# A change to a kernel

A Trainium2 kernel in raw Bass. Each change is traced through the code before it is run; then its result is given, and at the end why.

## The inputs

From the reference program:

~~~python
D_MODEL = 1024
BATCH = 1
SEQ = 256
DEPTH = 2
GRID_W = 64
N_MEM = 256
HEAD_DIM = 64
N_MIX_HEADS = D_MODEL // HEAD_DIM
ML_HEADS = (3 * N_MIX_HEADS) // 8
NA_HEADS = (N_MIX_HEADS - ML_HEADS) // 2
GLA_HEADS = N_MIX_HEADS - ML_HEADS - NA_HEADS
ML_DIM = ML_HEADS * HEAD_DIM
NA_DIM = NA_HEADS * HEAD_DIM
GLA_DK = HEAD_DIM // 2
GLA_KDIM = GLA_HEADS * GLA_DK
GLA_VDIM = GLA_HEADS * HEAD_DIM
D_MIX = ML_DIM + NA_DIM + GLA_VDIM
GLA_RANK = 16
GLA_TAU = 16.0
NA_KH_MAX = 8
NA_KW = 16
ML_CHUNK = 128
GLA_CHUNK = 64
X_HEADS = 4
X_HEAD_DIM = D_MODEL // X_HEADS
D_FF = ((8 * D_MODEL // 3 + 127) // 128) * 128
EPS = 1e-6
IN_SIZES = (ML_DIM, ML_DIM, ML_DIM, ML_DIM, 4 * ML_HEADS,
            NA_DIM, NA_DIM, NA_DIM,
            GLA_KDIM, GLA_KDIM, GLA_VDIM, GLA_VDIM, 2 * GLA_RANK)
IN_COLS = sum(IN_SIZES)
kernel_name = 'hybrid_mlstm_natten_gla_encoder'
~~~

The reference program's inputs, by name, type and shape:

~~~text
x: float32 [1, 256, 1024]
mem: float32 [1, 256, 1024]
mix_norm_g: float32 [2, 1024]
w_in: float32 [2, 1024, 3512]
ml_conv_w: float32 [2, 3, 768]
ml_conv_b: float32 [2, 768]
ml_gate_b: float32 [2, 4, 6]
ml_norm_g: float32 [2, 384]
na_rpb: float32 [2, 5, 15, 31]
gla_a_w2: float32 [2, 2, 16, 160]
gla_a_b: float32 [2, 2, 160]
gla_norm_g: float32 [2, 320]
w_out: float32 [2, 1024, 1024]
xattn_norm_g: float32 [2, 1024]
mem_norm_g: float32 [2, 1024]
w_xq: float32 [2, 1024, 1024]
w_xk: float32 [2, 1024, 1024]
w_xv: float32 [2, 1024, 1024]
w_xo: float32 [2, 1024, 1024]
ffn_norm_g: float32 [2, 1024]
w_up: float32 [2, 1024, 5632]
ffn_conv_w: float32 [2, 3, 2816]
ffn_conv_b: float32 [2, 2816]
w_down: float32 [2, 2816, 1024]
final_norm_g: float32 [1024]
~~~

## The kernel

This version passes the check below. Parts that the changes do not touch are left out, as marked.

~~~python
from contextlib import ExitStack
import concourse.bass as bass
from concourse import mybir
F32 = mybir.dt.float32
F32R = mybir.dt.float32r
ALU = mybir.AluOpType
ACT = mybir.ActivationFunctionType
AX = mybir.AxisListType
P = 128
DM, T, DEPTH = 1024, 256, 2
GW, DH = 64, 64
MLH, NAH, GLH = 6, 5, 5
# ... lines 13 to 18 stand in the diff
NP = FF // 256
EPS = 1e-6
NEG = -1e30
# ... lines 22 to 25 left out
C_GK = C_GQ + GK
C_GV = C_GK + GK
# ... lines 28 to 87 left out
def layer_events(l):
    j = []
    def job(name, bank, unit=None, at=l):
        j.append(((at, name), bank, unit and (at, unit)))
# ... lines 92 to 100 left out
        job("xk1", 0, "xk1")
    job("gq", 1, "gq")
    job("mix", 6, "mix")
# ... lines 104 to 111 stand in the diff
        for i in range(4):
            job(f"mt_{i}", i)
    tm("v", (7, 6))
# ... lines 115 to 126 left out
    for h in range(NAH + 2):
# ... lines 128 to 136 left out
            tm("gg", (7, 6))
        for i in NA_FILL[l][h]:
            if i % 2:
# ... lines 140 to 146 stand in the diff
    used("xv0a")
    job("xv0_0", 0)
    for i in range(4):
        job(f"go{i}", 2 + i)
# ... lines 151 to 181 left out
for _l in range(1, DEPTH):
# ... lines 183 to 186 left out
XATTN = (("xq", 0), ("xq", 1), ("xq", 2), ("xs", 0), ("xs", 1), ("xq_begun", 3), ("xs", 2), ("xq", 3), ("xt", 0), ("xt", 1),
         ("xt", 2), ("xs", 3), ("xo_", 0), ("xo_", 1), ("xt", 3), ("xo_", 2), ("xo_", 3))
# ... lines 189 to 195 stand in the diff
    s += ["v0", "v1"]
    for h in range(MLH):
        v += [f"mlb{h}", f"mls{h}"]
# ... lines 199 to 203 left out
    for h in range(NAH + 2):
# ... lines 205 to 208 left out
        s += [f"xk{i // 2}" for i in NA_FILL[l][h] if i % 2]
        if h < NAH and h % 2 == 0:
            v += [f"nas{n}" for n in range(h, min(h + 2, NAH))]
# ... lines 212 to 218 stand in the diff
    s += ["xs0", "xs1", "xs2", "xs3"]
    v += ["xq0", "xq1", "xq2", "xq3", "xt0", "xt1", "xt2", "xt3"]
    v += ["xw00", "xw01", "xw10", "xw11"]
    s = [(l, n) for n in s]
    s += [(l + 1, "xk0")] if l + 1 < DEPTH else []
# ... lines 224 to 232 left out
DRAIN = {}
for _e, _names in zip("AD", ([x for l in range(DEPTH) for x in layer_drains(l)[i]] for i in range(2))):
    for _i, _n in enumerate(_names):
        DRAIN[_n] = (_e, _i + 1)
# ... lines 237 to 247 left out
R_CW, R_CB, R_GB = 40, 58, 64
# ... lines 249 to 254 left out
def build(nc, a, out):
    with ExitStack() as ctx:
        def sb(name, shape, dt=F32):
            return ctx.enter_context(nc.sbuf_tensor(name, shape, dt))
        def sem(name):
            return ctx.enter_context(nc.semaphore(name))
# ... lines 261 to 269 left out
        gsplit = sb("gsplit", [P, T], F32R)
        ones = sb("ones", [P, T])
        mlm = sb("mlm", [P, 2, T])
# ... lines 273 to 279 stand in the diff
        with ExitStack() as early:
            xql = early.enter_context(nc.sbuf_tensor("xql", [P, KT * T + HALF], F32R))
        with ExitStack() as early:
            early.enter_context(nc.sbuf_tensor("queries_keys", [P, 6 * T], F32))
# ... lines 284 to 287 left out
        with ExitStack() as mixer:
# ... lines 289 to 291 left out
            gv = mixer.enter_context(nc.sbuf_tensor("gv", [P, TT, GV], F32))
# ... lines 293 to 298 left out
        gq = sb("gq", [P, 2, T])
        gk = sb("gk", [P, 2, T])
        gaT = sb("gaT", [P, T])
# ... lines 302 to 306 left out
        gsb = sb("gsb", [24, T])
# ... lines 308 to 318 left out
        perm = sb("perm", [24, 2, 64])
# ... lines 320 to 352 left out
        gI, gF, gE, gB, gA = (carve(T, at=3072 + i * T)[0:64, :] for i in range(5))
        hraw = carve(TT, 2, MLH, DH + 1, at=4352)
        zs = carve(4, T)
# ... lines 356 to 358 left out
        b2 = carve(4, T)
        b4 = carve(4, T)
        b3 = carve(4, T)
        ktx = carve(2, TT, P)
        kty = carve(2, TT, 32)
        at = carve(GLH, 2, TT, LG)
# ... lines 365 to 372 left out
        mtm = xk[:].rearrange("p a b -> p (a b)").rearrange("p (t c) -> p t c", t=TT)
# ... lines 374 to 392 left out
        te_done = sem("te_done")
        mix_lo_ready = sem("mix_lo_ready")
        squared = sem("squared")
        drained = {"A": sem("drained_act"), "D": sem("drained_dve")}
        const_ready = sem("const_ready")
        tok_in = [sem(f"tok_in{t}") for t in range(TT)]
        mem_in = sem("mem_in")
        prm_in = sem("prm_in")
        gate_in = sem("gate_in")
# ... lines 402 to 407 left out
        xlo_ready = drained["L"] = sem("xlo_ready")
# ... lines 409 to 424 left out
        zb_ready = sem("zb_ready")
        zl_ready = sem("zl_ready")
# ... lines 427 to 432 stand in the diff
        xk_hi_ready = sem("xk_hi_ready")
        xk_lo_ready = sem("xk_lo_ready")
# ... lines 435 to 448 left out
        def is_filled(eng, l, name):
            eng.wait_ge(te_done, DONE[l, name])
        def is_used(eng, l, unit):
            eng.wait_ge(te_done, USED[l, unit])
        def is_drained(eng, l, name):
            e, i = DRAIN[l, name]
            eng.wait_ge(drained[e], i)
# ... lines 456 to 473 left out
        def _(sp):
            for t in range(TT):
                sp.dma_start(h[:, t, :], a["x"][t * P:(t + 1) * P, :]).then_inc(tok_in[t], 16)
            def load(gu):
                if gu >= RING:
                    sp.wait_ge(lo_done, gu - RING + 1)
                (l, _), m, k0, nk, cols = UNITS[gu]
                dst = raw[:, gu % RING, 0:SIZE[gu]].rearrange("p (k n) -> p k n", k=nk)
                if m == "w_few":
                    sp.dma_start(dst, a[m][l, cols[0][0] // P]).then_inc(landed[gu % RING], 16)
# ... lines 484 to 486 left out
                for c, n in cols:
                    sp.dma_start(dst[:, :, o:o + n], src[:, c:c + n].rearrange("(k p) n -> p k n", p=P)).then_inc(landed[gu % RING], 16)
                    o += n
            def load_gates(l):
# ... lines 491 to 498 stand in the diff
                    sp.dma_start(pcols[:], a["params"]).then_inc(prm_in, 16)
                if name == "nqk4" and l == 0:
                    sp.wait_ge(const_ready, 3)
                    load_gates(0)
                    for t in range(TT):
                        sp.dma_start(mtm[:, t, :], a["mem"][t * P:(t + 1) * P, :]).then_inc(mem_in, 16)
                if name == "nq":
                    if l:
                        sp.wait_ge(mixed_ready, l)
                    for half in range(2):
                        for hh in range(NAH):
                            off = (hh * 15 + 5 - half) * 31 - 48
                            v = a["na_rpb"][l:l + 1]
# ... lines 512 to 518 stand in the diff
            lo_is(sp, DEPTH - 1, "mem", KT - 1)
            hi_is(sp, DEPTH - 1, "mem", KT - 1)
            sp.dma_start(gfin, bass.AP(a["final_norm_g"].tensor, 0, [[0, P], [1, DM]])).then_inc(gfin_in, 16)
            for t, n, by, count in ((0, 0, 0, 1), (0, 1, 0, 2), (1, 1, 1, 1)):
                c = slice(512 * n, 512 * n + 512)
                sp.wait_ge(fin_ready[by], count)
                sp.dma_start(out[t * P:(t + 1) * P, c], tmb[:, t, c]).then_inc(stored, 16)
            sp.wait_ge(stored, 16 * 2 * TT)
        @block.gpsimd
        def _(pool):
# ... lines 529 to 557 left out
            for half in range(2):
                q = slice(64 * half, 64 * half + 64)
                sel(glm[q, 0], ALU.is_ge, 0.0, 0, [[0, TT], [1, LG]], -1)
                sel(glm[q, 1], ALU.is_ge, 0.0, 0, [[0, TT], [-1, LG]], 1)
                sel(win[q, 0:48], ALU.is_ge, NEG, -63 + 8, [[1, 48]], 1)
                sel(win[q, 16:64], ALU.is_ge, NEG, 63 + 7 - 16, [[-1, 48]], -1)
            sel(bdm[:], ALU.is_ge, 0.0, 0, [[-32, 4], [0, DH]], 1)
# ... lines 565 to 570 stand in the diff
            pe.wait_ge(const_ready, 2)
            def keep_clock(n, bank):
                for _ in range(n):
                    mm(bank[:, 0:P], ident[:], ident[:], start=True, stop=True)
            keep_clock(12, ps[BANK[0, "qk0"]])
            turns = [0]
            for l in range(DEPTH):
                def bank(name, *shape):
                    return bank_of(l, name, *shape)
                def free(name, at=l):
                    prev = before(at, name)
                    if prev:
                        is_drained(pe, *prev)
# ... lines 584 to 594 left out
                def fm_blocks(name, group, blocks, fresh=False, at=l, stepped=False):
# ... lines 596 to 610 left out
                    if blocks[-1][2] == KT and blocks[-1][0] == WCOLS[UNIT[u]] // P - 1:
                        last.then_inc(te_done, 1)
                def fm_alternating(name, group, fresh, ks=range(KT)):
# ... lines 614 to 625 left out
                    if ks[-1] == KT - 1:
                        last.then_inc(te_done, 1)
                def fm_unit(name, group, fresh=False, stepped=False):
                    fm_blocks(name, group, [(f, 0, KT) for f in range(WCOLS[UNIT[l, name]] // P)], fresh, stepped=stepped)
                def input_is(group, kk):
                    if group == "mx" and kk in NA_K:
                        is_drained(pe, l, f"nao{kk - 3}")
                    if group != "mx" or kk in MIXED_K:
                        lo_is(pe, l, group, kk)
                def tm_half(unit, half, names, n, group, fresh=False, tokens=(0, 1), ks=range(4), first=0, ends=3):
                    have((l, unit + half))
                    hi, lo = weights((l, unit + half), 4)
                    for t in tokens:
# ... lines 639 to 649 left out
                        if (half == "b" or t == TT - 1) and k == ends:
                            last.then_inc(te_done, 1)
                def tm_alternating(unit, names, n, group, fresh):
# ... lines 653 to 663 left out
                    last.then_inc(te_done, 1)
# ... lines 665 to 672 left out
                def turn_tokens(group, t):
                    turns[0] += 1
                    pe.wait_ge(xn_ready, turns[0])
                    for i in range(4):
                        for k in (i, i + 4):
                            last = nc.tensor.transpose(turned_bank(l, group, k)[:, t * P:(t + 1) * P], tmb[:, t, k * P:(k + 1) * P], ident[:])
                        if t == TT - 1:
                            last.then_inc(te_done, 1)
# ... lines 681 to 690 left out
                fm_unit("gq", "n1", True)
                fm_unit("mix", "n1")
                fm_unit("qk0", "n1")
                fm_unit("nqk4", "n1")
# ... lines 695 to 710 stand in the diff
                    pe.wait_ge(memn_ready, TT)
                    for i in range(4):
                        free(f"mt_{i}")
                        for kk in range(2):
                            for t in range(TT):
                                k = 2 * i + kk
                                last = nc.tensor.transpose(bank(f"mt_{i}", 2, T)[:, kk, t * P:(t + 1) * P],
                                                           mtm[:, t, k * P:(k + 1) * P], ident[:])
                        last.then_inc(te_done, 1)
# ... lines 720 to 725 left out
                last.then_inc(te_done, 1)
                def decay_rows(hh):
# ... lines 728 to 732 left out
                    last.then_inc(te_done, 1)
                def ml_output(g):
                    is_drained(pe, l, f"mls{g}")
# ... lines 736 to 742 left out
                    last.then_inc(te_done, 1)
                for hh in range(MLH + 1):
# ... lines 745 to 750 left out
                    if hh < MLH and hh % 2 == 0:
# ... lines 752 to 754 left out
                        for jt in range(TT):
                            for x in range(2):
# ... lines 757 to 759 left out
                                if jt:
                                    last.then_inc(te_done, 1)
                    if hh < MLH:
                        fill(ML_FILL[hh])
                is_drained(pe, l, "nk")
                for hh in range(NAH + 2):
                    if hh in NA_OUT:
                        p = NA_OUT.index(hh)
                        is_drained(pe, l, f"nat{NA_PAIRS[p][-1]}")
# ... lines 769 to 774 left out
                        last.then_inc(te_done, 1)
                    if 1 <= hh <= NAH:
# ... lines 777 to 782 left out
                        last.then_inc(te_done, 1)
                    if hh < NAH and hh % 2 == 0:
                        both = range(hh, min(hh + 2, NAH))
                        for n in both:
                            free(f"nas{n}")
                        for t in range(TT):
                            for n in both:
                                r, j = slice(64 * (n % 2), 64 * (n % 2) + 64), n // 2
                                last = mm(bank(f"nas{n}", TT, T)[:, t, :], naq[r, j, t * P:(t + 1) * P], nak[r, j, :], start=True, stop=True)
                                if t == TT - 1:
                                    last.then_inc(te_done, 1)
# ... lines 794 to 803 left out
                free("kt0")
                free("kt1")
# ... lines 806 to 808 left out
                last.then_inc(te_done, 1)
                for d in range(2):
                    for t in range(TT):
                        last = nc.tensor.transpose(bank("kt1", 4, P)[:, 2 * d + t, 0:32], b4[0:32, d * 2 + 1, t * P:(t + 1) * P], ident[0:32, 0:32])
# ... lines 813 to 827 stand in the diff
                def rows(c):
                    return slice(64 * (c % 2), 64 * (c % 2) + 64)
                def cols(c):
                    return slice(c * LG, c * LG + LG)
                def kv_wide(i, n, d, c):
                    return mm(bank(f"kv{i}", 2, T)[:, n, :], ktx[rows(c), d, c // 2, :], gv[rows(c), c // 2, 0:256],
                              start=True, stop=True, skip_group_check=True)
                kv_wide(0, 0, 0, 0)
                kv_wide(1, 0, 0, 1)
                kv_wide(0, 1, 0, 2).then_inc(te_done, 1)
                kv_wide(1, 1, 1, 3).then_inc(te_done, 1)
                kv_wide(2, 0, 1, 2)
                kv_wide(3, 0, 1, 1)
                for n in range(3):
                    for i, (d, c) in ((2, ((0, 0), (0, 2), (1, 2))[n]), (3, ((0, 1), (1, 3), (1, 1))[n])):
                        last = mm(bank(f"kv{i}")[0:32, 256 + n * 64:320 + n * 64], kty[rows(c), d, c // 2, :], gv[rows(c), c // 2, 256:320],
                                  start=True, stop=True, skip_group_check=True)
                        if n == 2:
                            last.then_inc(te_done, 1)
# ... lines 847 to 853 stand in the diff
                carried = [(d, c, c if d == 0 else NCH - 1 - c) for d in range(2) for c in ((1, 2, 3), (0, 1, 2))[d]]
                begun = set()
                for d, c, n in carried:
                    mm(bank(f"go{c}")[rows(c), 0:256], b2[:, 2 * d, cols(c)], st[:, d, n - 1, 0:256],
                       start=c not in begun, stop=False, skip_group_check=True)
                    begun.add(c)
# ... lines 860 to 872 stand in the diff
                pe.wait_ge(mixed_ready, l + 1)
                for i in range(4):
                    free(f"mx_{i}")
# ... lines 876 to 880 left out
                    last.then_inc(te_done, 1)
# ... lines 882 to 892 left out
                for kind, hh in XATTN:
# ... lines 894 to 899 left out
                    elif kind == "xs":
                        pe.wait_ge(xk_lo_ready, 2 * l + hh // 2 + 1)
                        is_drained(pe, l, f"xq{hh}")
# ... lines 903 to 914 left out
                    else:
                        pe.wait_ge(xv_lo_ready, TT * (l + 1))
                        is_drained(pe, l, f"xt{hh}")
# ... lines 918 to 923 left out
                    last.then_inc(te_done, 1)
# ... lines 925 to 964 left out
        def _(act):
# ... lines 966 to 971 left out
            def drain(ins):
                ins.then_inc(drained["A"], 1)
            def table(f):
                A(spare[:, :], eps[:, :], f)
            def square(t, n, junk=tmb):
# ... lines 977 to 980 left out
                else:
                    A(rt[:, t:t + 1], ss[:, t, 1:2], ACT.Sqrt, scale=1.0 / DM, bias=ss[:, t, 0:1]).then_inc(rstd_ready, 1)
            def square_all(src, t):
                link(A(tmb[:, t, :], src[:, t, :], ACT.Square, accum_out=ss[:, t, 0:1]))
                A(rt[:, t:t + 1], ss[:, t, 0:1], ACT.Sqrt, scale=1.0 / DM, bias=eps[:, :]).then_inc(rstd_ready, 1)
            nhi = [0]
            def hi_upto(l, unit):
                while nhi[0] <= UNIT[l, unit]:
# ... lines 989 to 992 left out
                    A(weight(whi, gu), raw[:, gu % RING, 0:SIZE[gu]], ACT.Copy).then_inc(hi_done, 1)
# ... lines 994 to 999 left out
            A(rt[:, 1:2], ss[:, 1, 0:1], ACT.Sqrt, scale=1.0 / DM, bias=eps[:, :]).then_inc(rstd_ready, 1)
            for l in range(DEPTH):
                pcol = pcols[:, l, :]
                def bank(name, *shape):
                    return bank_of(l, name, *shape)
# ... lines 1005 to 1013 left out
                def memory_hi(group, at, ks):
                    for k in ks:
                        A(PAIR[group][0][:, k, :], memT[:, k, :], ACT.Copy, scale=pcols[:, at, R_MN + k:R_MN + k + 1]).then_inc(xhi_ready, 1)
                def take_xk(at, j):
                    is_filled(act, at, f"xk{j}")
                    drain(A(xk[:, 2 * j:2 * j + 2, :], bank_of(at, f"xk{j}", 2, T), ACT.Copy))
                def take(nm):
# ... lines 1021 to 1023 left out
                    if nm == "gk":
                        drain(A(gk[:, 0, :], b2T[:, 0, :], ACT.Copy))
                    elif nm == "nq":
                        A(backwards(naq[:, 0, :]), forwards(b2T[:, 0, :]), ACT.Copy, scale=DH ** -0.5)
                        drain(A(backwards(naq[:, 1, :]), forwards(b2T[:, 1, :]), ACT.Copy, scale=DH ** -0.5))
                    elif nm == "nk":
                        drain(A(nak[:, 0:2, :], b2T, ACT.Copy))
                    elif nm[0] == "o":
                        drain(A(eo[:, int(nm[-1]), :], b[:, 0:ML], ACT.Tanh, scale=0.5))
                    elif nm[:2] == "gg":
                        t = int(nm[-1])
                        A(gg[:, t, :], b[:, 0:GV], ACT.Copy)
                        drain(A(eg[:, t, :], b[:, 0:GV], ACT.Tanh, scale=0.5))
                    else:
                        drain(A((nav if nm[:2] == "nv" else gv)[:, int(nm[-1]), :], b[:, 0:GV], ACT.Copy))
# ... lines 1039 to 1042 left out
                else:
                    for t, n in ((0, 0), (0, 1), (1, 0)):
                        is_drained(act, l - 1, f"fd_{2 * n + t}")
                        square(t, n)
                    split_hi("mix")
                    is_drained(act, l - 1, "fd_3")
# ... lines 1049 to 1051 left out
                    take_xk(l, 1)
                split_hi("qk0")
                act.wait_ge(const_ready, 4)
# ... lines 1055 to 1064 stand in the diff
                        j = 2 * i + f
# ... lines 1066 to 1079 stand in the diff
                A(backwards(naq[0:64, 2, :]), forwards(b[0:64, 0:T]), ACT.Copy, scale=DH ** -0.5)
                drain(A(nak[0:64, 2, :], b[64:128, 0:T], ACT.Copy))
                if l:
# ... lines 1083 to 1093 stand in the diff
                act.wait_ge(zb_ready, l + 1)
                link(A(zb, zb, ACT.Exp))
                conv(1)
                split_hi("vb")
                A(gE[:, :], gE[:, :], ACT.Ln, bias=ones[0:64, 0:1]).then_inc(gln_ready, 1)
                A(zb, zb, ACT.Ln, bias=ones[:, 0:1]).then_inc(zl_ready, 1)
                conv(2)
                if l == 0:
                    for i in range(4):
                        is_filled(act, l, f"mt_{i}")
                        drain(A(memT[:, 2 * i:2 * i + 2, :], bank(f"mt_{i}", 2, T), ACT.Copy))
                for i in range(3):
                    if i == 1:
                        split_hi("nq")
                    is_drained(act, l, f"qk{i}")
                    A(qe[:, 2 * i:2 * i + 2, :], qk[:, 2 * i:2 * i + 2, :], ACT.Tanh, scale=0.5).then_inc(tanh_ready, 1)
                for t in range(TT):
                    is_filled(act, l, f"v{t}")
                    drain(A(mv[:, t, :, 0:DH], bank(f"v{t}")[:, 0:ML].rearrange("p (h d) -> p h d", d=DH), ACT.Copy))
                split_hi("nk")
                is_drained(act, l, "gt")
# ... lines 1115 to 1118 left out
                for hh in range(MLH + 1):
                    if hh < MLH:
                        is_drained(act, l, f"mlb{hh}")
                        A(E[:, hh % 2, :], E[:, hh % 2, :], ACT.Exp).then_inc(e_ready, 1)
                    if hh:
                        g = hh - 1
                        is_filled(act, l, f"mlo{g}")
                        drain(A(hraw[:, :, :, g, :], bank(f"mlo{g}")[:, 0:260].rearrange("p (t d e) -> p t d e", t=TT, d=2), ACT.Copy))
                    if hh < MLH:
                        for i, nm in enumerate(ML_FILL[hh]):
                            if i < len(ahead[hh]):
                                split_hi(ahead[hh][i])
                            if hh == MLH - 1 and i == 0:
                                act.wait_ge(bc_ready, l + 1)
                                is_drained(act, l, f"mls{hh}")
                                A(b1[:], zc, ACT.Exp, scale=1.0 / 16).then_inc(eb_ready, 1)
                                A(b3[:], zc, ACT.Exp, scale=-1.0 / 16).then_inc(eb_ready, 1)
                            take(nm)
                split_hi("xk2" if l else "xk0")
                for hh in range(NAH + 2):
                    if hh in NA_OUT:
# ... lines 1140 to 1142 left out
                        A(forwards(yna_hi[r, p, :]), backwards(bank(f"nao{p}")[r, 0:T]), ACT.Copy).then_inc(na_hi_ready, 1)
                    if 1 <= hh <= NAH:
                        is_filled(act, l, f"nat{hh - 1}")
                        drain(A(npt[:, (hh - 1) % 2].rearrange("p a b c -> p (a b c)"), bank(f"nat{hh - 1}"), ACT.Copy))
                    if hh < NAH and hh % 2 == 0:
                        for n in range(hh, min(hh + 2, NAH)):
                            is_drained(act, l, f"nas{n}")
                            for t in range(TT):
                                last = A(np_[:, n % 2, t, :], np_[:, n % 2, t, :], ACT.Exp, scale=-1.0,
                                         bias=nmax[:, 2 * n + t:2 * n + t + 1], accum_out=nsum[:, 2 * n + t:2 * n + t + 1])
# ... lines 1153 to 1165 left out
                def head_root(v, i):
                    act.wait_ge(hsum_ready, 2 * l + i)
                    A(v, v, ACT.Sqrt, scale=1.0 / DH, bias=eps[:, :]).then_inc(hroot_ready, 1)
# ... lines 1169 to 1172 left out
                drain(A(xv[:, 0, 0:512], bank("xv0_0"), ACT.Copy))
                for i in range(4):
                    is_filled(act, l, f"go{i}")
                    q = slice(64 * (i % 2), 64 * (i % 2) + 64)
                    drain(A(glh[q, i // 2].rearrange("p h d -> p (h d)"), bank(f"go{i}")[q, 0:GV], ACT.Copy))
# ... lines 1178 to 1212 left out
                def soft(hh):
                    act.wait_ge(xmax_ready, XH * l + hh + 1)
                    for t in range(TT):
                        last = A(xp[:, hh, t, :], bank(f"xs{hh}", TT, T)[:, t, :], ACT.Exp,
                                 bias=nmax[:, 2 * hh + t:2 * hh + t + 1], accum_out=nsum[:, 2 * hh + t:2 * hh + t + 1])
# ... lines 1218 to 1269 left out
                for p in range(NP):
# ... lines 1271 to 1281 left out
                    is_drained(act, l, f"fa{p}")
                    A(fy[:, p % 2], fy[:, p % 2], ACT.Gelu_apprx_tanh).then_inc(gelu_ready, 1)
                    is_drained(act, l, f"fg{p}")
                    A(fhi[:, p % 2], fu[:, p % 2], ACT.Copy).then_inc(fhi_ready, 1)
# ... lines 1286 to 1288 left out
            for t in range(TT):
                for n in range(2):
                    is_drained(act, DEPTH - 1, f"fd_{2 * n + t}")
                    square(t, n, xv)
            act.wait_ge(gained_ready, 5)
            A(tmb[:, 1, 0:512], tmb[:, 1, 0:512], ACT.Copy, scale=rt[:, 1:2]).then_inc(last_ready, 1)
# ... lines 1295 to 1297 left out
        def _(dve):
            V = nc.vector
# ... lines 1300 to 1309 left out
            def drain(ins):
                ins.then_inc(drained["D"], 1)
# ... lines 1312 to 1333 left out
            for l in range(DEPTH):
                pcol = pcols[:, l, :]
                def bank(name, *shape):
                    return bank_of(l, name, *shape)
                def split_lo(unit):
                    lo_upto(l, unit)
# ... lines 1340 to 1352 left out
                def added(name, n, t):
                    is_filled(dve, l, f"{name}{n}{t}")
                    hh = h[:, t, n * 512:(n + 1) * 512]
                    drain(tt(hh, hh, bank(f"{name}{n}{t}"), ALU.add))
                if l == 0:
                    dve.wait_ge(tok_in[1], 16)
                    V.tensor_tensor_reduce(tmb[:, 1, :], h[:, 1, :], h[:, 1, :], 1.0, 0.0, ALU.mult, ALU.add, ss[:, 1, 0:1]).then_inc(squared, 1)
                    for t in range(TT):
                        dve.wait_ge(tok_in[t], 16)
                        normed(t)
                    dve.wait_ge(prm_in, 16)
# ... lines 1364 to 1375 stand in the diff
                    b = bank(f"qk{i}", 2, T)
                    for f in range(2):
                        j = 2 * i + f
                        ins = stt(y[:, f, 1:T], b[:, f, 0:T - 1], pcol[:, R_CW + j:R_CW + j + 1], y[:, f, 1:T], ALU.mult, ALU.add)
                    link(ins)
                    for f in range(2):
                        j = 2 * i + f
                        ins = stt(y[:, f, 0:T - 1], b[:, f, 1:T], pcol[:, R_CW + 12 + j:R_CW + 13 + j], y[:, f, 0:T - 1], ALU.mult, ALU.add)
                    drain(ins)
                conv(0)
# ... lines 1386 to 1397 stand in the diff
                split_lo("vb")
                dve.wait_ge(gln_ready, l + 1)
                link(stt(gF[:, :], gF[:, :], 0.0, gE[:, :], ALU.min, ALU.subtract))
                V.tensor_tensor_scan(gB[0:32, :], ones[0:32, :], gF[0:32, :], 0.0, ALU.mult, ALU.add)
                link(V.tensor_tensor_scan(gB[32:64, ::-1], ones[32:64, :], gF[32:64, ::-1], 0.0, ALU.mult, ALU.add))
                link(tt(gI[:, :], gI[:, :], gB[:, :], ALU.subtract))
                V.tensor_tensor_scan(gA[0:32, :], gI[0:32, :], gI[0:32, :], 0.0, ALU.max, ALU.max)
                link(V.tensor_tensor_scan(gA[32:64, ::-1], gI[32:64, ::-1], gI[32:64, ::-1], 0.0, ALU.max, ALU.max))
# ... lines 1406 to 1410 left out
                for i in range(3):
                    dve.wait_ge(tanh_ready, 3 * l + i + 1)
                    y = qk[:, 2 * i:2 * i + 2, :]
                    stt(y, qe[:, 2 * i:2 * i + 2, :], 1.0, y, ALU.add, ALU.mult).then_inc(qk_ready, 1)
                split_lo("nq")
                is_filled(dve, l, "gt")
                drain(V.tensor_copy(gt[:].rearrange("p t k c -> p (t k) c"), bank("gt", 4, P)[:, :, 0:64]))
                is_drained(dve, l, "gt")
                def decayed():
                    dve.wait_ge(eb_ready, 2 * l + 2)
                    is_drained(dve, l, "gk")
# ... lines 1422 to 1431 left out
                def heads_sum(a, b):
                    is_drained(dve, l, f"mlo{b - 1}")
# ... lines 1434 to 1444 left out
                for hh in range(MLH):
# ... lines 1446 to 1453 left out
                    drain(stt(e[:, 512:768], nb[:, 1, :], aj(1, 1), mlm[:, 1, :], ALU.add, ALU.min))
# ... lines 1455 to 1463 left out
                    drain(stt(w[:, 512:768], s[:, 1, :], sc, e[:, 512:768], ALU.mult, ALU.mult))
# ... lines 1465 to 1468 left out
                    if hh == 1:
# ... lines 1470 to 1472 left out
                        V.tensor_tensor_scan(bc[:, 1023:511:-1], reset[:], la[:, 1023:511:-1], 0.0, ALU.mult, ALU.add).then_inc(bc_ready, 1)
# ... lines 1474 to 1481 left out
                def head_squares(v, squares, n, nh):
                    link(tt(squares, v, v, ALU.mult))
                    V.reduce_sum(hs[:, n:n + 2 * nh].rearrange("p (t h) -> p t h", t=TT), squares, AX.X).then_inc(hsum_ready, 1)
# ... lines 1485 to 1501 left out
                def heads_lo(p):
                    dve.wait_ge(na_hi_ready, 3 * l + p + 1)
                    r = slice(0, 64 * len(NA_PAIRS[p]))
                    drain(tt(forwards(yna_lo[r, p, :]), backwards(bank(f"nao{p}")[r, 0:T]), forwards(yna_hi[r, p, :]), ALU.subtract))
                for hh in range(NAH + 2):
                    if hh < NAH and hh % 2 == 0:
                        if hh == 0:
                            dve.wait_ge(bias_ready, l + 1)
                        for n in range(hh, min(hh + 2, NAH)):
# ... lines 1511 to 1515 left out
                            drain(last)
# ... lines 1517 to 1533 left out
                    if hh == 4:
                        shares_of(4)
                        split_lo("xv0a")
                    if hh == 5:
                        heads_lo(1)
                is_filled(dve, l, "kt0")
                drain(V.tensor_copy(ktx[:].rearrange("p a b c -> p (a b c)"), bank("kt0")))
# ... lines 1541 to 1547 stand in the diff
                                  glm[:].rearrange("p a b c -> p (a b c)"), ALU.mult)
                    drain(last)
                split_lo("xv0b")
                for i in range(4):
                    is_filled(dve, l, f"kv{i}")
# ... lines 1553 to 1562 left out
                dve.sem_inc(drained["D"], 4)
# ... lines 1564 to 1576 left out
                is_drained(dve, l, "go3")
# ... lines 1578 to 1602 left out
                def queries_lo(i):
                    dve.wait_ge(xq_hi_ready, 4 * l + i + 1)
                    ks = slice(2 * i, 2 * i + 2)
                    drain(stt(xq_lo[:, ks, :], bank(f"xq{i}", 2, T), XD ** -0.5, xq_hi[:, ks, :], ALU.mult, ALU.subtract))
                def most(hh):
                    is_filled(dve, l, f"xs{hh}")
                    V.tensor_reduce(nmax[:, 2 * hh:2 * hh + 2], bank(f"xs{hh}", TT, T), AX.X, ALU.max, negate=True).then_inc(xmax_ready, 1)
                def shares(g):
                    is_drained(dve, l, f"xs{g}")
# ... lines 1612 to 1618 left out
                def turned_lo(hh):
                    dve.wait_ge(xpt_hi_ready, XH * l + hh + 1)
                    drain(tt(xptl[:, hh].rearrange("p a b -> p (a b)"), bank(f"xt{hh}"), xpth[:, hh].rearrange("p a b -> p (a b)"), ALU.subtract))
# ... lines 1622 to 1753 left out
~~~

## The check

Each version is built for the chip and then run in the instruction-level simulator with its race detector on. The run must end, and the outputs must be finite and agree with the reference within bounds. A version can fail by a data race, a semaphore race, a deadlock, NaN or inf, wrong values, a read of memory that it has not written, or a refusal by the build. The simulator fills memory that was never written with NaN and refuses most reads of bytes that still belong to an earlier tile.

## Change 1, to the kernel above

~~~diff
--- before.py
+++ after.py
@@ -13,6 +13,7 @@
 ML, NA, GK, GV = MLH * DH, NAH * DH, GLH * 32, GLH * DH
 TT, KT = T // P, DM // P
 RANK, LG = 16, 64
+GATE_ROWS = ((0, 32), (64, 96))
 NCH = T // LG
 XH, XD = 4, 256
 FF = 2816
@@ -104,8 +105,8 @@
     job("qk0", 7, "qk0")
     job("nqk4", 0, "nqk4")
     job("gp", 1)
-    job("z0", 2)
-    job("z1", 3)
+    for name, b in (("z00", 2), ("z01", 3), ("z10", 5), ("z11", 6)):
+        job(name, b)
     job("qk1", 4, "qk1")
     job("qk2", 5, "qk2")
     if l == 0:
@@ -140,7 +141,7 @@
                 job(f"xk{i // 2}", (7, 6)[i // 2 % 2], f"xk{i // 2}")
     job("kt0", 5)
     job("kt1", 7)
-    for i in range(4):
+    for i in (1, 2, 3, 0):
         job(f"ga{i}", i)
     for i in range(4):
         job(f"kv{i}", 4 + i)
@@ -189,7 +190,7 @@
 def layer_drains(l):
     s, v = [], []
     s += ["xk1"] if l else []
-    s += ["gq", "mix", "nqk4", "z0", "z1"]
+    s += ["gq", "mix", "nqk4", "z00", "z01", "z10", "z11"]
     v += ["qk0", "gp", "qk1", "qk2", "gt"]
     if l == 0:
         s += [f"mt_{i}" for i in range(4)]
@@ -212,7 +213,7 @@
         if h in NA_OUT[:2]:
             v.append(f"nao{NA_OUT.index(h)}")
     v += ["kt0", "kt1", "nao2"]
-    v += [f"ga{i}" for i in range(4)] + [f"kv{i}" for i in range(4)]
+    v += [f"ga{i}" for i in (1, 2, 3, 0)] + [f"kv{i}" for i in range(4)]
     s += ["xv0_0"] + [f"go{i}" for i in range(4)] + ["xv0_1"]
     v += ["wo00", "wo01", "wo10", "wo11"]
     s += ["xv1_0", "xv1_1"]
@@ -273,7 +274,7 @@
         glm = sb("glm", [P, 2, TT, LG])
         bdm = sb("bdm", [P, 4, DH])
         reset = sb("reset", [P, 2 * T])
-        w2 = sb("w2", [P, 2, 256])
+        w2 = sb("w2", [P, P])
         with ExitStack() as early:
             qk = early.enter_context(nc.sbuf_tensor("qk", [P, 6, T], F32))
             naq = early.enter_context(nc.sbuf_tensor("naq", [P, 3, T], F32))
@@ -427,6 +428,7 @@
         bc_ready = sem("bc_ready")
         eb_ready = sem("eb_ready")
         qd_ready = sem("qd_ready")
+        at_ready = sem("at_ready")
         state_ready = sem("state_ready")
         hsum_ready = sem("hsum_ready")
         hroot_ready = sem("hroot_ready")
@@ -491,8 +493,10 @@
                 sp.dma_start(gbias[:, :], a["ml_gate_b"][l:l + 1].rearrange("o g k -> (o g k)").rearrange("(g k) -> g k", k=1)
                              ).then_inc(gate_in, 16)
                 for z in range(2):
-                    sp.dma_start(w2[96 + RANK * z:96 + RANK * (z + 1), z, 0:GK],
-                                 a["gla_a_w2"][l:l + 1, z].rearrange("o r k -> (o r) k")).then_inc(gate_in, 16)
+                    for d in range(2):
+                        r, n = GATE_ROWS[z][d] + RANK * d, min(P, GK - P * z)
+                        sp.dma_start(w2[r:r + RANK, 0:n],
+                                     a["gla_a_w2"][l:l + 1, d, :, P * z:P * z + n].rearrange("o r k -> (o r) k")).then_inc(gate_in, 16)
             for gu in range(U):
                 l, name = UNITS[gu][0]
                 if name == "mix" and l == 0:
@@ -512,7 +516,7 @@
                             src = bass.AP(v.tensor, v.offset + off, [[1, GW], [31, 6], [1, GW]])
                             sp.dma_start(bt[64 * half:64 * half + 64, hh], src).then_inc(bt_in, 16)
                 if name == "gva" and l + 1 < DEPTH:
-                    is_filled(sp, l, "z1")
+                    is_filled(sp, l, "z11")
                     is_drained(sp, l, "mix")
                     load_gates(l + 1)
                 load(gu)
@@ -565,6 +569,10 @@
             sel(bdm[:], ALU.is_ge, 0.0, 31, [[32, 4], [0, DH]], -1)
             step(g.memset(reset[:].rearrange("p (c n) -> p c n", n=LG)[:, :, 0:1], 0.0))
             pool.sem_inc(const_ready, 1)
+            for l in range(DEPTH):
+                pool.wait_ge(drained["D"], DRAIN[l, "ga0"][1])
+                both = [at[:, :, d].rearrange("p h a b -> p h (a b)") for d in range(2)]
+                g.tensor_tensor(both[0], both[0], both[1], ALU.add).then_inc(at_ready, 1)
         @block.tensor
         def _(pe):
             mm = nc.tensor.matmul
@@ -695,16 +703,19 @@
                 pe.wait_ge(const_ready, 5)
                 free("gp")
                 is_drained(pe, l, "mix")
-                mm(bank("gp")[0:64, 0:T], perm[:, 0, :], gsb[:, :], start=True, stop=True)
-                mm(bank("gp")[0:64, T:2 * T], perm[:, 1, :], gsb[:, :], start=True, stop=True).then_inc(te_done, 1)
+                mm(bank("gp")[0:64, 0:T], perm[:, 0, :], gsb[:, :], start=True, stop=True, skip_group_check=True)
+                mm(bank("gp")[64:P, 0:T], perm[:, 1, :], gsb[:, :], start=True, stop=True, skip_group_check=True).then_inc(te_done, 1)
                 if l:
                     fm_blocks("qk1", "n1", [(0, 0, 4)])
-                pe.wait_ge(gate_in, 16 * 3 * (l + 1))
+                pe.wait_ge(gate_in, 16 * 5 * (l + 1))
                 for z in range(2):
-                    free(f"z{z}")
                     for d in range(2):
-                        last = mm(bank(f"z{z}", 2, T)[:, d, :], w2[96:128, d, P * z:P * z + P], gaT[96:128, :], start=True, stop=True)
-                    last.then_inc(te_done, 1)
+                        free(f"z{z}{d}")
+                for z in range(2):
+                    for d in range(2):
+                        r = slice(GATE_ROWS[z][d], GATE_ROWS[z][d] + 2 * RANK)
+                        last = mm(bank(f"z{z}{d}")[:, 0:T], w2[r, :], gaT[r, :], start=True, stop=True, skip_group_check=True)
+                        last.then_inc(te_done, 1)
                 fm_blocks("qk1", "n1", [(0, 4 if l else 0, KT), (1, 0, KT)])
                 fm_unit("qk2", "n1")
                 if l == 0:
@@ -813,15 +824,16 @@
                 last.then_inc(te_done, 1)
                 for i in range(4):
                     free(f"ga{i}")
-                    for hh in ([0, 4] if i == 0 else [i]):
-                        lane, r = (0, slice(32 * hh, 32 * hh + 32)) if hh < 4 else (1, slice(0, 32))
-                        for d in range(2):
-                            for c in range(NCH):
-                                q = slice(64 * (c % 2), 64 * (c % 2) + 64)
-                                cc = slice(c * LG, c * LG + LG)
-                                last = mm(bank(f"ga{i}", 2, 2, TT, LG)[q, hh // 4, d, c // 2, :], b3[r, 2 * d + lane, cc], b2[r, 2 * d + lane, cc],
-                                          start=True, stop=True, skip_group_check=True)
-                    last.then_inc(te_done, 1)
+                for d in range(2):
+                    for c in range(NCH):
+                        for hh in (0, 1, 2, 3, 4):
+                            lane, r = (0, slice(32 * hh, 32 * hh + 32)) if hh < 4 else (1, slice(0, 32))
+                            q = slice(64 * (c % 2), 64 * (c % 2) + 64)
+                            cc = slice(c * LG, c * LG + LG)
+                            last = mm(bank(f"ga{hh % 4}", 2, 2, TT, LG)[q, hh // 4, d, c // 2, :], b3[r, 2 * d + lane, cc], b2[r, 2 * d + lane, cc],
+                                      start=True, stop=True, skip_group_check=True)
+                            if (d, c) == (1, NCH - 1) and hh:
+                                last.then_inc(te_done, 1)
                 is_drained(pe, l, "kt1")
                 for i in range(4):
                     free(f"kv{i}")
@@ -847,7 +859,7 @@
                 xv0 = ("xv0_0", "xv0_1")
                 tm_half("xv0", "a", xv0, 512, "mem")
                 tm_half("xv0", "b", xv0, 512, "mem", tokens=(0,))
-                is_drained(pe, l, "ga3")
+                pe.wait_ge(at_ready, l + 1)
                 pe.wait_ge(state_ready, l + 1)
                 for i in range(4):
                     free(f"go{i}")
@@ -860,13 +872,12 @@
                 for d, c, n in carried:
                     mm(bank(f"go{c}")[rows(c), 256:320], b2[0:32, 2 * d + 1, cols(c)], st[0:32, d, n - 1, 256:320],
                        start=False, stop=False, skip_group_check=True)
-                for d in range(2):
-                    for hh in range(GLH):
-                        for c in range(NCH):
-                            last = mm(bank(f"go{c}")[rows(c), hh * DH:(hh + 1) * DH], at[rows(c), hh, d, c // 2, :],
-                                      gv[rows(c), c // 2, hh * DH:(hh + 1) * DH], start=False, stop=d == 1, skip_group_check=True)
-                            if d == 1 and hh == GLH - 1:
-                                last.then_inc(te_done, 1)
+                for hh in range(GLH):
+                    for c in range(NCH):
+                        last = mm(bank(f"go{c}")[rows(c), hh * DH:(hh + 1) * DH], at[rows(c), hh, 0, c // 2, :],
+                                  gv[rows(c), c // 2, hh * DH:(hh + 1) * DH], start=False, stop=True, skip_group_check=True)
+                        if hh == GLH - 1:
+                            last.then_inc(te_done, 1)
                 xv1 = ("xv1_0", "xv1_1")
                 tm_half("xv0", "b", xv0, 512, "mem", tokens=(1,))
                 tm_half("xv1", "a", xv1, 512, "mem")
@@ -1055,10 +1066,6 @@
                 is_filled(act, l, "gq")
                 drain(A(gq[:, 0, :], bank("gq", 2, T)[:, 0, :], ACT.Copy, scale=32 ** -0.5))
                 split_hi("nqk4")
-                if l == 0:
-                    act.wait_ge(mem_in, 16 * TT)
-                    for t in range(TT):
-                        square_all(mtm, t)
                 def conv(i):
                     is_filled(act, l, f"qk{i}")
                     for f in range(2):
@@ -1066,14 +1073,19 @@
                         last = A(qk[:, j, :], bank(f"qk{i}", 2, T)[:, f, :], ACT.Identity,
                                  scale=pcol[:, R_CW + 6 + j:R_CW + 7 + j], bias=pcol[:, R_CB + j:R_CB + j + 1])
                     last.then_inc(conv_ready, 1)
-                act.wait_ge(gate_in, 16 * 3 * (l + 1))
+                act.wait_ge(gate_in, 16 * 5 * (l + 1))
                 is_filled(act, l, "mix")
                 b = bank("mix")
                 A(gsb[:, :], b[0:24, 0:T], ACT.Identity, bias=gbias[:, :])
-                A(gaT[96:128, :], b[96:128, 0:T], ACT.Copy)
+                for r in (0, 32, 64, 96):
+                    A(gaT[r:r + 32, :], b[96:128, 0:T], ACT.Copy)
                 A(gq[0:32, 1, :], b[32:64, 0:T], ACT.Copy, scale=32 ** -0.5)
                 drain(A(gk[0:32, 1, :], b[64:96, 0:T], ACT.Copy))
                 split_hi("qk1")
+                if l == 0:
+                    act.wait_ge(mem_in, 16 * TT)
+                    for t in range(TT):
+                        square_all(mtm, t)
                 conv(0)
                 is_filled(act, l, "nqk4")
                 b = bank("nqk4")
@@ -1083,11 +1095,10 @@
                     split_hi("va")
                 act.wait_ge(const_ready, 5)
                 for z in range(2):
-                    is_filled(act, l, f"z{z}")
                     for d in range(2):
-                        last = A(zs[:, 2 * d + z, :], bank(f"z{z}", 2, T)[:, d, :], ACT.Identity,
-                                 bias=pcol[:, R_GB + 2 * d + z:R_GB + 2 * d + z + 1])
-                    drain(last)
+                        is_filled(act, l, f"z{z}{d}")
+                        drain(A(zs[:, 2 * d + z, :], bank(f"z{z}{d}")[:, 0:T], ACT.Identity,
+                                bias=pcol[:, R_GB + 2 * d + z:R_GB + 2 * d + z + 1]))
                 split_hi("va")
                 act.wait_ge(gates_ready, l + 1)
                 A(gE[:, :], gE[:, :], ACT.Exp)
@@ -1364,12 +1375,12 @@
                     split_lo("gq")
                 turned("n1", R_MIX)
                 split_lo("nqk4")
+                split_lo("qk1")
                 if l == 0:
                     dve.wait_ge(mem_in, 16 * TT)
                     for t in range(TT):
                         inverse_root(t)
                         ts(mtm[:, t, :], mtm[:, t, :], rt[:, t:t + 1], None, ALU.mult).then_inc(memn_ready, 1)
-                split_lo("qk1")
                 def conv(i):
                     dve.wait_ge(conv_ready, 3 * l + i + 1)
                     y = qk[:, 2 * i:2 * i + 2, :]
@@ -1386,12 +1397,12 @@
                 dve.wait_ge(const_ready, 5)
                 is_filled(dve, l, "gp")
                 V.tensor_copy(gI[:, :], bank("gp")[0:64, 0:T])
-                drain(V.tensor_copy(gF[:, :], bank("gp")[0:64, T:2 * T]))
+                drain(V.tensor_copy(gF[:, :], bank("gp")[64:P, 0:T]))
                 is_drained(dve, l, "gp")
                 stt(gE[:, :], gF[:, :], -1.0, gF[:, :], ALU.mult, ALU.min).then_inc(gates_ready, 1)
                 if l:
                     split_lo("va")
-                is_drained(dve, l, "z1")
+                is_drained(dve, l, "z11")
                 stt(zb, zs[:], -1.0, zs[:], ALU.mult, ALU.min).then_inc(zb_ready, 1)
                 split_lo("va")
                 conv(1)
@@ -1541,7 +1552,7 @@
                 is_filled(dve, l, "kt1")
                 drain(V.tensor_copy(kty[:].rearrange("p a b c -> p (a b) c"), bank("kt1", 4, P)[:, :, 0:32]))
                 heads_lo(2)
-                for i in range(4):
+                for i in (1, 2, 3, 0):
                     is_filled(dve, l, f"ga{i}")
                     for hh in ([4, 0] if i == 0 else [i]):
                         last = tt(at[:, hh].rearrange("p a b c -> p (a b c)"), bank(f"ga{i}", 2, T)[:, hh // 4, :],
~~~

### Trace

1. Hunks in order.
 - `GATE_ROWS` is new.
 - Jobs `z0`,`z1` (banks 2,3) become `z00`,`z01`,`z10`,`z11` (banks 2,3,5,6).
 - `ga` jobs and drains take the order 1,2,3,0; z drains become four.
 - `w2` goes from [P,2,256] to [P,P].
 - Semaphore `at_ready` is new.
 - `load_gates` issues four `w2` DMAs instead of two; its guard becomes `z11`.
 - Pool gains one add over `at` per layer.
 - PE: `gp` halves go to partitions 0:64 and 64:128; `gate_in` target becomes 80(l+1); z matmuls use four row groups; `ga` loops are reordered; `go` waits `at_ready` and reads only direction 0.
 - ACT: `square_all` of `mtm` moves after `split_hi("qk1")`; `gaT` is copied four times; z drains are single.
 - DVE: `split_lo("qk1")` moves ahead of the memory norm; `gF` source and `ga` order change.

2. Gate weights. With `r = GATE_ROWS[z][d] + RANK * d`: z=0,d=0 gives rows 0..15; z=0,d=1 gives 48..63; z=1,d=0 gives 64..79; z=1,d=1 gives 112..127. GK is 160, so n is 128 for z=0 and 32 for z=1. The matmul slices are 0:32, 32:64, 64:96, 96:128. Each `gaT` group is a copy of `b[96:128]`, ranks of d=0 then d=1. For d=1 the weights sit at offset 16 of the group, matching the second rank block. Values are right provided the other 16 rows, and columns 32..127 for z=1, are zero. The clear of `w2` is in Pool lines left out; the printed lines neither narrow it nor change it. The old kernel also needed zeros in the other direction's rows, so a clear exists; its extent is not shown.

3. Does `gate_in` add up? One `gbias` DMA plus four gives 5 × 16 = 80. PE and ACT both wait `16 * 5 * (l + 1)`: 80, then 160. Layer 1's DMAs are issued after `is_filled(sp, l, "z11")` and `is_drained(sp, l, "mix")`. z11 is the last reader of `w2`, and the Trainium skill's TensorE page states that matmuls complete in program order, so all four reads are over. The ACT bias read is over with `mix`. Both waiters passed 80 before 160 can begin. Every wait is for a full total.

4. Banks and events of the z group. PE increments `te_done` at gp, z00, z01, z10, z11, then qk1, qk2, the job order. `free("z11")` meets `mix` on bank 6, drained by ACT's `gk` copy and already awaited for gp. Bank 5's next job is qk2, which now follows z10; bank 6's next is v1 after z11; mt_2 and mt_3 follow z00 and z01. These predecessors come from `before`, built from the same job list. Could four concurrent row groups collide? They write banks 2,3,5,6, one each, so two row tiles never share a bank. ACT drains z00, z01, z10, z11 in the listed order, with `zs` index `2 * d + z` and the same bias index. DVE waits z11, the last.

5. `gp`. The first matmul fills partitions 0:64, columns 0:256; the second fills 64:128, same columns. Quadrants 0-1 and 2-3 are disjoint, so neither start clears bits the other needs, and nothing accumulates. DVE reads `bank("gp")[64:P, 0:T]` into the 64-partition `gF`, a single PSUM input with a 64-partition start; ACT already shifts partitions this way for `nak`, and the destination starts on a quadrant. The increment is on the second matmul. Closed.

6. Moved `square_all`. It writes `tmb`, `ss`, `rt` and used to precede the `mix` drain. Now gp may run before it finishes; can DVE then touch an aliased carve (`gI`, `gF`) too early? DVE first executes the `l == 0` norm, where `inverse_root(t)` needs `rt` from `square_all`, followed by conv(0), which waits `conv_ready` issued by ACT after `square_all`. Thus the DVE gate copies remain behind it. `split_hi("qk1")` on ACT now precedes `square_all` and `split_lo("qk1")` on DVE precedes the norm, so both engines take them in the same order and neither split stands behind the memory norm. The `mtm` DMAs are issued at unit `nqk4`, before qk1's load, so `mem_in` reaches 32. PE first needs `memn_ready` after qk2. No cycle.

7. `ga` loops. First trip d=0,c=0: hh 0..3 write banks 0..3 from rows 0,32,64,96; hh=4 writes bank 0, second half, from rows 0:32. Bank 0 gets hh 0 and 4, both row tile 0; each other bank has one row tile. Middle trip d=0,c=3: q is 64:128, c//2=1. Last trip d=1,c=3: hh=0 has no increment, hh=1,2,3,4 increment, which are ga1, ga2, ga3, ga0 as in the job list. Each region is a single start/stop matmul, so bits cleared by neighbours cost nothing. The four frees precede all matmuls; DVE's kt0, kt1 and `heads_lo(2)` drains depend on PE work already issued, so they can proceed.

8. Does the DVE drain order fit? DVE runs 1,2,3, then 0 with hh 4,0; `layer_drains` lists the same. Pool waits `DRAIN[l, "ga0"][1]`, the last `at` writer's count. The kv step `sem_inc(drained["D"], 4)` lies later and cannot supply that count early.

9. Pool add. `at[:, :, d]` is [P,5,2,64], merged to [P,5,128]; both inputs and the output are in SBUF, legal for GpSimd. In-place output equals input 0 element for element. `at_ready` goes 1, then 2; PE waits l+1 before reading `at[..., 0, ...]`. Attention is linear in `at` with the same `gv`, and the masks were applied before the add, so the sum over d is preserved. `start=False` still adds onto the carried terms; chunks 0 and 3 have only one carried direction, yet each is begun with a start. For c=0, `carried` has d=1 and n=3; for c=3, d=0 and n=3.

10. Can layer 1's DVE writes to `at` overtake Pool's layer 0 reads? Pool completes, then PE passes `at_ready` and issues go0..go3, ACT drains go3, DVE waits go3 and proceeds to layer 1. Other tenants of the carve follow PE's use of `at` as well; their left-out lines cannot be checked. Pool's cross-core hazard does not arise between the two adds: each add touches the same partitions.

11. Forecast. No fault was found in the printed lines. The riskiest new access is Pool's in-place write of `at`, closed before by the wait on `ga0`'s drain and after by `pe.wait_ge(at_ready, l + 1)`. What remains open is the unseen extent of the `w2` clear and any unseen wait on an old name. The version should pass.

Verdict before the run: it passes the check (chance of passing: 82 in 100).

### Result

The version passed the check. It also gave the right result on a Trainium2 chip.

## Why change 1 passed

A near version failed with a data race:

~~~text
PsumBankConflict: PSUM bank conflict (core 0): PE WRITE(bank2) and the earlier PE WRITE(bank2) both use PSUM bank 2, partitions 0-31, and nothing orders them: the earlier instruction is PE instruction #151 and engine PE is only synchronized with PE instructions through #76. PSUM collision: two Tensor Engine matmuls from different row tiles (stationary operands at SBUF partitions 0 and 32, tiling mode 32x128) write the same PSUM bank quadrant (partitions 0-127 and 0-127) without ordering. The PE array runs different row tiles of one tiling mode concurrently; on trn2 this is NRT error 1004 (PSUM_COLLISION) at 4 or more fp32 columns per matmul and silently wrong sums at 1-2 columns.
[cut]
~~~

From that version to this one (the hunks that bear on the fault; 4 others are left out):

~~~diff
--- before.py
+++ after.py
@@ -106,6 +106,6 @@
     job("nqk4", 0, "nqk4")
     job("gp", 1)
-    job("z0", 2)
-    job("z1", 3)
+    for name, b in (("z00", 2), ("z01", 3), ("z10", 5), ("z11", 6)):
+        job(name, b)
     job("qk1", 4, "qk1")
     job("qk2", 5, "qk2")
@@ -710,9 +710,11 @@
                 pe.wait_ge(gate_in, 16 * 5 * (l + 1))
                 for z in range(2):
-                    free(f"z{z}")
+                    for d in range(2):
+                        free(f"z{z}{d}")
+                for z in range(2):
                     for d in range(2):
                         r = slice(GATE_ROWS[z][d], GATE_ROWS[z][d] + 2 * RANK)
-                        last = mm(bank(f"z{z}", 2, T)[:, d, :], w2[r, :], gaT[r, :], start=True, stop=True, skip_group_check=True)
-                    last.then_inc(te_done, 1)
+                        last = mm(bank(f"z{z}{d}")[:, 0:T], w2[r, :], gaT[r, :], start=True, stop=True, skip_group_check=True)
+                        last.then_inc(te_done, 1)
                 fm_blocks("qk1", "n1", [(0, 4 if l else 0, KT), (1, 0, KT)])
                 fm_unit("qk2", "n1")
~~~

The easiest place to break is the z matmuls. They now read `w2[r, :]` and `gaT[r, :]` at start partitions 0, 32, 64 and 96, so they are four row tiles that the array may run at once. Before the change all of them used `w2[96:128, ...]`, one row tile. Two matmuls could then share bank 2 or bank 3 in queue order.

The line that keeps the new form right is `for name, b in (("z00", 2), ("z01", 3), ("z10", 5), ("z11", 6))`, with the output `bank(f"z{z}{d}")[:, 0:T]`: one bank for each row tile.

The near version kept `job("z0", 2)` and wrote `bank(f"z{z}", 2, T)[:, d, :]`. There d=0 (rows 0:32) and d=1 (rows 32:64) both wrote bank 2, in disjoint columns. The message reports exactly bank 2 and stationary operands at partitions 0 and 32. Of the z matmuls only z=0 with d=0 and d=1 write bank 2, from exactly those start partitions and to all 128 output partitions, so they are the pair.

The rule is in the message and in the Trainium skill's PSUM page: row tiles of one tiling mode must not write one bank quadrant unordered, and disjoint columns do not help. Each matmul here writes 256 columns, above the message's limit of 4 for error 1004. The near version on a chip: not run.

The `ga` matmuls hold the same rule: bank 0 takes hh 0 and 4, both from rows 0:32, and banks 1 to 3 take one row tile each.

The trace in hindsight. The forecast was right. Step 4 decided it: it asked whether four concurrent row groups collide and closed that with banks 2, 3, 5 and 6. Step 7 closed the same question for `ga`. The last step ranked Pool's in-place add as the riskiest access; the near run points to the z banks instead. Step 2 rested on an unseen `w2` clear, step 4 on the unseen `before`, step 6 on the unseen order of `UNITS`, and step 10 on unseen Pool work and carve tenants. The simulator pass settles these for its race and memory checks. The right result on the chip shows that the output was right in that run.

To carry over. When matmuls that shared one row tile are moved to different 32-row start partitions, list the PSUM bank of each output and check that no two row tiles of one tiling mode write one bank quadrant unordered, even in disjoint columns.
